# A change to a kernel

A Trainium2 kernel in raw Bass. Each change is traced through the code before it is run; then its result is given, and at the end why.

## The inputs

From the reference program:

~~~python
D_MODEL = 1024
BATCH = 1
SEQ = 512
DEPTH = 2
N_AB_LAYERS = (DEPTH + 1) // 2
N_C_LAYERS = DEPTH // 2
M_HEADS = 4
M_QK_DIM = 64
M_V_DIM = 128
M_CHUNK = 64
GATE_SOFTCAP = 15.0
G_HEADS = 4
G_K_DIM = 128
G_V_DIM = 128
G_CHUNK = 64
SHORT_CONV = 4
C_HEADS = 8
C_K_DIM = D_MODEL // C_HEADS
C_V_DIM = D_MODEL // C_HEADS
C_CHUNK = 32
D_FF = 2816
FFN_CONV = 3
EPS = 1e-6
M_QK = M_HEADS * M_QK_DIM
M_V = M_HEADS * M_V_DIM
G_QK = G_HEADS * G_K_DIM
G_V = G_HEADS * G_V_DIM
AB_SPLITS = (M_QK, M_QK, M_V, M_V, M_HEADS, M_HEADS, G_QK, G_QK, G_V, G_V, G_HEADS, G_HEADS)
AB_SPLIT_IDX = tuple(int(s) for s in np.cumsum(AB_SPLITS)[:-1])
AB_IN = sum(AB_SPLITS)
AB_MIX = M_V + G_V
C_K_TOTAL = C_HEADS * C_K_DIM
C_MIX = C_HEADS * C_V_DIM
C_IN = 2 * C_K_TOTAL + 2 * C_MIX
DEPTH_2 = 1
CHUNK = 64
HEAD_DIM = 64
POOL_WINDOWS = (2, 4, 8, 16)
POOL_WIDTH = D_MODEL // 4
POOL_GROUP = POOL_WIDTH // len(POOL_WINDOWS)
DSA_WIDTH = 3 * D_MODEL // 8
FOX_WIDTH = 3 * D_MODEL // 8
def setup_inputs(seed=0):
    out = dict(first_inputs(seed))
    for name, value in second_inputs(seed + 1).items():
        if name != "x":
            out[name + "_2"] = value
    return out
def setup_inputs(seed=0):
    import zlib
    import numpy as np
    out = dict(_drawn_inputs(seed))
    spreads = {}
    factors = {'norm_g_2': 8.0, 'pool_scale_2': 4.994, 'fox_bf_2': 3.394, 'final_g_2': 2.8}
    for name, (base, spread) in spreads.items():
        noise = np.random.default_rng([zlib.crc32(name.encode()), seed]).standard_normal(out[name].shape)
        drawn = base * np.exp(spread * noise) if base else spread * noise
        out[name] = __import__('jax').numpy.asarray(drawn.astype(out[name].dtype))
    for name, factor in factors.items():
        out[name] = (out[name] * factor).astype(out[name].dtype)
    return out
~~~

## The kernel

This version passes the check below. Parts that the changes do not touch are left out, as marked.

~~~python
from contextlib import ExitStack
import numpy as np
import concourse.bass as bass
from concourse import mybir
from concourse.alu_op_type import AluOpType as ALU
F32 = mybir.dt.float32
F32R = mybir.dt.float32r
U32 = mybir.dt.uint32
ACT = mybir.ActivationFunctionType
AX = mybir.AxisListType.X
P = 128
T = 512
NT = T // P
D = 1024
KD = D // P
FF = 2816
KF = FF // P
EPS = 1e-6
# ... lines 19 to 25 stand in the diff
    CST[_n] = (_at, _w)
    _at += _w
NCST = _at
# ... lines 29 to 42 left out
    def link(self, ins):
        self.n += 1
        ins.then_inc(self.sem, 1)
        self.eng.wait_ge(self.sem, self.base + self.n)
# ... lines 47 to 49 left out
        before, per_step = self.enter
# ... lines 51 to 57 left out
class Core:
    def __init__(self, nc, a):
# ... lines 60 to 68 left out
        self.sq = sb("sq", [P, 2, T], F32)
        self.rstd = sb("rstd", [P, T], F32)
        self.cst = sb("cst_sb", [P, NCST], F32)
        self.col = sb("col_sb", [P, NCOL], F32)
# ... lines 73 to 82 left out
        self.ps = [nc.alloc_psum_tensor(f"bank{i}", [P, T], F32) for i in range(8)]
# ... lines 84 to 107 left out
        high, low = self.ws[s]
# ... lines 109 to 119 left out
    def count(self, slots, split=0, uncounted=0):
# ... lines 121 to 130 left out
    def project(self, out, j, ready=None, first=0, last=KD):
        for m in range(first, last):
            if ready:
                ready(m)
            s = slice(m * P, (m + 1) * P)
            ins = self.product(out, [x[:, s] for x in self.ws[j]], [x[:, m, :] for x in (self.uh, self.ul)], m == 0, m == KD - 1)
        return ins
    def turn(self, out, x):
        for c in range(NT):
            s = slice(c * P, (c + 1) * P)
            ins = self.nc.tensor.transpose(out[:, s], x[:, s], self.c("ident"))
        return ins
# ... lines 143 to 152 left out
    def c(self, name, lo=0, hi=None):
        at, w = CST[name]
        return self.cst[:, at + lo:at + (w if hi is None else hi)]
# ... lines 156 to 158 left out
class Opening:
    def __init__(self, k, tag, gain, slots, turns, tile, product, extra=0, later=False, early=None):
        self.early = early
        self.k, self.gain, self.slots, self.turns, self.tile, self.product, self.extra, self.later = k, gain, slots, turns, tile, product, extra, later
# ... lines 163 to 167 left out
    def high(self, act, m, lo=0, hi=T):
        k = self.k
        k.nc.scalar.activation(k.uh[:, m, lo:hi], k.x[:, m, lo:hi], ACT.Copy, scale=self.gain(m)).then_inc(self.u_high, 1)
    def low(self, dve, m):
        k = self.k
        dve.wait_ge(self.u_high, m + 1 + self.extra)
        k.nc.vector.scalar_tensor_tensor(k.ul[:, m, :], k.x[:, m, :], self.gain(m), k.uh[:, m, :].bitcast(F32), ALU.mult, ALU.subtract).then_inc(self.u_low, 1)
    def square(self, act, m, out):
        k = self.k
        k.nc.scalar.activation(out, k.x[:, m, :], ACT.Square).then_inc(self.squared, 1)
    def gather(self, dve, square, first=1, last=KD):
# ... lines 179 to 207 left out
    def project(self, pe, groups, ones=None):
        k = self.k
        for ms, js in groups:
            for m in ms:
                if m <= self.extra:
                    parts = 1 + self.extra if m == 0 else 1
# ... lines 214 to 343 left out
class KTiles:
# ... lines 345 to 348 left out
        self.pairs, self.split = tiles // 2, k.split
# ... lines 350 to 357 left out
        ins = k.product(k.ps[m][:, :], [x[:, m * P:(m + 1) * P] for x in k.ws[2 + s]], [x[:, :] for x in self.sp2[s]], start, stop)
# ... lines 359 to 364 left out
    def multiply(self, pe, free):
        k, last = self.k, self.tiles - 2
# ... lines 367 to 393 left out
        high, low = self.sp2[s]
        one = lambda x: x.rearrange("p (a t) -> p a t", a=1)
        self.k.nc.vector.tensor_tensor(one(low[:, :]), self.src_tiles[:, bass.ds(n, 1), :], one(high[:, :]).bitcast(F32), ALU.subtract).then_inc(self.src_split, 1)
    def high(self, act):
        k = self.k
        with act.Fori(1, self.pairs) as i:
            for s in range(2):
                k.wait_product(act, 2 * i + s - 2)
                k.split_high(act, 2 + s, i)
                self.src(act, 2 * i + s, s)
    def low(self, dve):
        k = self.k
        with dve.Fori(1, self.pairs) as i:
            for s in range(2):
                k.split_low(dve, 2 + s, 2 * i + s)
                self.rest(dve, 2 * i + s, s)
    def count(self, split):
        self.k.count({2: self.pairs, 3: self.pairs}, split=split, uncounted=2)
class Halves:
    def __init__(self, k, tag, weights, order, heads, ahead=(), own=()):
        self.k, self.weights, self.order, self.ahead = k, weights, order, ahead
# ... lines 415 to 423 left out
    def turn(self, n):
        return n + 2 if n == 7 and self.ahead else n
# ... lines 426 to 435 left out
        high, low = k.ws[s]
# ... lines 437 to 440 left out
    def high(self, act, j):
        k = self.k
        k.nc.scalar.activation(self.u[j][0], k.y[:, self.order[j], :], ACT.Copy).then_inc(self.src_high, 1)
    def low(self, dve, j):
        k = self.k
        dve.wait_ge(self.src_high, j + 1)
        k.nc.vector.tensor_tensor(self.u[j][1], k.y[:, self.order[j], :], self.u[j][0].bitcast(F32), ALU.subtract).then_inc(self.src_split, 1)
# ... lines 448 to 452 left out
        ins = k.product(k.ps[m][:, :], [x[:, c:c + P] for x in k.ws[s]], self.u[j], j == 0, j == KD - 1)
# ... lines 454 to 462 left out
def half_out(k, tag, half, gain_post, gain_next, reload=()):
# ... lines 464 to 469 left out
    parts = [slice(0, T // 2), slice(T // 2, T)]
    def square(m):
        return mx[:, m + 2, :] if 2 <= m < 6 else k.sq[:, m % 2, :]
# ... lines 473 to 567 left out
def half_last(k, half, gain):
# ... lines 569 to 574 left out
    square = lambda m: k.y[:, m, :]
    total = lambda m: k.x[:, m, :] if m < kept else k.ps[m][:, :]
    order = [m for pair in zip(range(kept, KD), list(range(kept)) + [None] * KD) for m in pair if m is not None]
# ... lines 578 to 631 left out
def ffn(k, tag, layer, gain_next, ahead):
# ... lines 633 to 653 left out
    parts = [slice(0, T // 2), slice(T // 2, T)]
# ... lines 655 to 659 left out
    def square(m):
        return mx[:, m + 2, :] if 2 <= m < 6 else k.sq[:, m % 2, :]
    with nc.Block() as block:
# ... lines 663 to 716 left out
        def _(act):
            k.go(first)
            def high(i, s):
                k.wait_product(act, 4 * i + s - 4)
                k.split_high(act, s, i)
            def step(i):
                start, after, last = (isinstance(i, int) and i == x for x in (0, 1, n - 1))
# ... lines 724 to 785 left out
        def _(dve):
            k.go(first)
            ch = Chain(dve, chained)
            def step(i):
                start, after, last = (isinstance(i, int) and i == x for x in (0, 1, n - 1))
# ... lines 791 to 869 left out
def hgrn2(k, weights, half):
# ... lines 871 to 873 left out
    H = HC
    scale = P ** -0.5
# ... lines 876 to 882 left out
    S = sb("c_S", [P, NT - 1, P], F32)
# ... lines 884 to 889 left out
     o_done, osb_ready, osq_ready, nrm_done, rs_ready, y_ready, ch_act, ch_dve) = (sem("c_" + s) for s in (
         "f_taken q_taken g_taken raw_ready v_turned v_ready f_clamped sig_ready ft_ready logf_ready q_ready gate_ready g_ready "
         "kdf_ready e_ready kd_ready qd_ready tr_done kdt_ready kv_done s_ready diff_ready lexp_ready x_ready lv_done at_done "
         "o_done osb_ready osq_ready nrm_done rs_ready y_ready ch_act ch_dve").split())
# ... lines 894 to 905 left out
    def rows(b):
        return P - b if b >= 16 else P
# ... lines 908 to 913 left out
    with nc.Block() as block:
# ... lines 915 to 928 left out
        def _(pe):
            early_products = [(j, m) for j in range(KD - 1) for m in range(4)]
            def project(h, lo, hi):
# ... lines 932 to 940 left out
            def mix(lo, hi):
# ... lines 942 to 1020 left out
        def _(act):
            ch = Chain(act, ch_act)
            def high(h, s):
                k.wait_product(act, 4 * h + s - 4)
                k.split_high(act, s, h)
# ... lines 1026 to 1039 left out
            def silu_gate(h):
                act.wait_ge(g_taken, h + 1)
                if h:
                    act.wait_ge(y_ready, h)
                nc.scalar.activation(gate[:, :], graw[:, :], ACT.Silu).then_inc(gate_ready, 1)
# ... lines 1045 to 1168 left out
        def _(dve):
# ... lines 1170 to 1178 left out
            def low(h, s):
                k.split_low(dve, s, 4 * h + s)
            def take(h, s, out, done):
                k.wait_product(dve, 4 * h + s)
                bank = b_o if h == 1 and s == 0 else k.ps[s]
                nc.vector.tensor_tensor(out[:, :], bank[:, :], k.rn[:, :], ALU.mult).then_inc(done, 1)
# ... lines 1185 to 1196 left out
            def keys(h):
# ... lines 1198 to 1208 left out
                ch.link(nc.vector.tensor_tensor_scan(G[:, :], k.c("reset"), logf[:, :], 0.0, ALU.mult, ALU.add))
# ... lines 1210 to 1224 left out
            def diagonal(h):
                take(h, 3, vraw, raw_ready)
                dve.wait_ge(lv_done, 8 * h + 1)
                nc.vector.tensor_tensor(chunks(at), chunks(b_x0), mask("ident", 0), ALU.mult).then_inc(at_done, 1)
            def state(h):
                dve.wait_ge(e_ready, h + 1)
                dve.wait_ge(kv_done, h + 1)
                ch.link(nc.vector.tensor_copy(S[:, 0, :], b_kv[:, 0:P]))
                ch.link(nc.vector.scalar_tensor_tensor(S[:, 1, :], S[:, 0, :], E[:, 2 * P - 1:2 * P], b_kv[:, P:2 * P], ALU.mult, ALU.add))
                nc.vector.scalar_tensor_tensor(S[:, 2, :], S[:, 1, :], E[:, 3 * P - 1:3 * P], b_kv[:, 2 * P:3 * P], ALU.mult, ALU.add).then_inc(s_ready, 1)
            def out(h):
                dve.wait_ge(osb_ready, h + 1)
                dve.wait_ge(gate_ready, h + 1)
                ch.link(nc.vector.tensor_tensor(gate[:, :], gate[:, :], osb[:, :], ALU.mult))
                dve.wait_ge(rs_ready, h + 1)
                nc.vector.scalar_tensor_tensor(k.y[:, h, :], gate[:, :], k.p("cnorm", h), k.rstd[:, :], ALU.mult, ALU.mult).then_inc(y_ready, 1)
# ... lines 1241 to 1299 left out
HA = 4
CAP = 15.0
@phase
def mlstm(k, weights, ahead):
# ... lines 1304 to 1306 left out
    H = HA
# ... lines 1308 to 1310 left out
    A = sb("decay_rate", [HA, 1], F32)
# ... lines 1312 to 1314 left out
    rows = nc.dram_tensor("row_scratch", (3 * HA, T), F32).ap()
# ... lines 1316 to 1326 left out
    b0, b1, b2, b3, b4, b5, b6, b7 = k.ps
# ... lines 1328 to 1334 left out
     d_masked, st_done, wt_ready, num_done, den_taken, squared, tot_ready, on_scaled, o_turned, y_ready, ch_act, ch_dve, ch_pool) = (sem("m_" + s) for s in (
         "qk_taken og_taken v_taken v_turned v_ready v_ones tapped convolved qk_ready og_clamped og_ready m_spread bcm_ready arg_ready d_ready "
         "d_masked st_done wt_ready num_done den_taken squared tot_ready on_scaled o_turned y_ready ch_act ch_dve ch_pool").split())
    def cs(c):
        return slice(c * P, (c + 1) * P)
# ... lines 1340 to 1345 left out
    with nc.Block() as block:
# ... lines 1347 to 1371 left out
        def _(pe):
            def project(h, s, lo=0, hi=KD):
# ... lines 1374 to 1396 left out
                return nc.tensor.matmul(bank[:, :], k.c("sel", h * P, h * P + P)[0:HA, :], row, start=True, stop=True)
# ... lines 1398 to 1416 left out
            def body(h):
                n, f = h + 1, h + 2
                slots = {H: (0, 1), H + 1: (2, 3)}.get(f, (0, 1, 2))
                units = [(min(f, H), s, m) for s in slots for m in range(KD)]
# ... lines 1421 to 1470 left out
        def _(act):
            ch = Chain(act, ch_act)
            def high(h, s):
                k.wait_product(act, 3 * h + s - 3)
                k.split_high(act, s, h)
            def tap(h):
                act.wait_ge(qk_taken, h + 1)
                nc.scalar.activation(acc[:, :], b_qk(h)[:, :], ACT.Copy, scale=k.p("mconv", 4 * h + 3)).then_inc(tapped, 1)
# ... lines 1479 to 1566 left out
        def _(pool):
            def low(h, s):
                k.split_low(pool, s, 3 * h + s)
            def masked(h):
# ... lines 1571 to 1593 left out
        def _(dve):
            ch = Chain(dve, ch_dve)
            def take(h, s, out, done):
                k.wait_product(dve, 3 * h + s)
                return nc.vector.tensor_tensor(out, (b_qk(h) if s == 0 else k.ps[s])[:, :], k.rn[:, :], ALU.mult).then_inc(done, 1)
# ... lines 1599 to 1609 left out
            def convolve(h):
                dve.wait_ge(tapped, h + 1)
                for t in (2, 1, 0):
                    ins = nc.vector.scalar_tensor_tensor(acc[:, 3 - t:T], b_qk(h)[:, 0:T - 3 + t], k.p("mconv", 4 * h + t), acc[:, 3 - t:T], ALU.mult, ALU.add)
                    if t:
                        ch.link(ins)
                ins.then_inc(convolved, 1)
# ... lines 1617 to 1647 left out
            def out(h):
                dve.wait_ge(o_turned, h + 1)
                dve.wait_ge(og_ready, h + 1)
                nc.vector.scalar_tensor_tensor(k.y[:, h, :], ogs[h % 3], k.p("mnorm", h), b4[:, :], ALU.mult, ALU.mult).then_inc(y_ready, 1)
            def body(h):
# ... lines 1653 to 1675 left out
                if h == 1:
                    dve.wait_ge(gb_in, 32)
                    dve.wait_ge(cols_ready, 1)
                    last = k.bcg[:, 0, :, :].rearrange("p h (c l) -> p h c l", l=P)[:, :, :, P - 1]
# ... lines 1680 to 1716 left out
            nc.vector.tensor_tensor_scan(r_G, k.c("reset")[0:HA, :], r_sp, 0.0, ALU.mult, ALU.add).then_inc(g_rows, 1)
# ... lines 1718 to 1722 left out
def delta(k, weights, out_tiles):
    nc = k.nc
    sem, sb = k.sem, k.sb
    H, NL = HA, len(LEVELS)
    scale = P ** -0.5
    q, kk, v, rk, dec, db, EG, nwT, vn, on, vb, Un = (sb("g_" + s, [P, T], F32) for s in "q k v rk dec db EG nwT vn o vb U_wide".split())
# ... lines 1729 to 1731 left out
    B, HP = 32, P // 2
    Ac, B0, Tc, Uc, Yc = (sb("g_" + s, [P, NT * B], F32) for s in ("A", "B0", "T", "U", "Y"))
    BT = sb("g_BT", [P, 4, NT * B], F32)
    Tn, Y6 = (sb("g_" + s, [P, NT, HP], F32) for s in ("T_wide", "Y_wide"))
    S = sb("g_S", [P, NT - 1, P], F32)
    ss = sb("g_ss", [P, NT], F32)
    epsp = sb("g_eps", [P, 1], F32)
    b0, b1, b2, b3, b4, b5, b6, b7 = k.ps
# ... lines 1740 to 1756 stand in the diff
    y_at = lambda h, l: 6 * h + l
    pairs = [(slice(i, i + B), slice(i + B, i + 2 * B)) for i in (0, 2 * B)]
    col = lambda kind, h, c: k.cols[:, kind, h, c:c + 1]
    def cs(c):
        return slice(c * P, (c + 1) * P)
    def chunks(x, lo=0, n=NT):
        return x[:, lo * P:(lo + n) * P].rearrange("p (c l) -> p c l", l=P)
    def mask(name, lo=0, n=NT):
        return k.c(name, lo, lo + P).rearrange("p (a l) -> p a l", a=1).to_broadcast([P, n, P])
    def c32(c):
        return slice(c * B, (c + 1) * B)
    def rows(r):
        return slice(r * B, (r + 1) * B)
    def small(x):
        return x.rearrange("p (c j) -> p c j", j=B)
    def small_mask(name, l=0):
# ... lines 1773 to 1782 stand in the diff
            more = k.first_loads(sp, [weights[s, :, :] for s in range(4)])
            for n, (s, h) in enumerate(order):
# ... lines 1785 to 1798 left out
        def _(pe):
            def project(s, h, lo, hi):
                for m in range(lo, hi):
                    if m == 0:
# ... lines 1803 to 1812 stand in the diff
                        else:
                            pe.wait_ge(at_ready if s else masked, h)
# ... lines 1815 to 1819 left out
            def turn(bank, x):
                for c in range(NT):
                    ins = nc.tensor.transpose(bank[:, cs(c)], x[:, cs(c)], k.c("ident"))
                return ins
# ... lines 1824 to 1827 left out
            def norms(h):
                bk, bq, _ = banks(h)
                pe.wait_ge(sq_ready, h + 1)
                nc.tensor.matmul(bq[:, :], k.c("ones"), k.sq[:, 0, :], start=True, stop=True)
                nc.tensor.matmul(bk[:, :], k.c("ones"), k.sq[:, 1, :], start=True, stop=True).then_inc(nrm_qk, 1)
            def keys(h):
                bk, bq, bt_ = banks(h)
                pe.wait_ge(qk_ready, h + 1)
# ... lines 1836 to 1842 stand in the diff
                if h == H - 1:
                    pe.wait_ge(s_ready, 3 * H)
# ... lines 1845 to 1855 stand in the diff
                        ins = nc.tensor.matmul(bank[rows(r), c32(c)], lhsT[rows(r), c32(c)], rhs[rows(r), c32(c)],
                                               start=True, stop=True, tile_position=(r * B, r * B))
                return ins
            def level(h, l, fill):
                pe.wait_ge(bt_ready, 4 * h + l)
                pe.wait_ge(t_ready, t_at(h, l - 1))
                blockwise(b4, BT[:, l - 1, :], Tc).then_inc(y_done, 1)
                fill(l, 0)
                pe.wait_ge(y_copied, y_at(h, l))
                if l > 1:
                    pe.wait_ge(u_ready, u_at(h, l - 1))
                else:
                    pe.wait_ge(*((s_ready, 3 * h) if h else (kdb_ready, 1)))
                blockwise(b6, Uc, Yc).then_inc(z_done, 1)
            def level_32(h, fill):
                A = Ats[h % 2]
                pe.wait_ge(t_ready, t_at(h, 4))
# ... lines 1873 to 1879 left out
                pe.wait_ge(u_ready, u_at(h, 4))
                for c in range(NT):
                    for e, o in pairs:
                        if e.start == 0:
                            nc.tensor.matmul(b6[o, c32(c)], Uc[o, c32(c)], Yc[o, c32(c)], start=True, stop=True, tile_position=(o.start, o.start))
                        ins = nc.tensor.matmul(b6[e, c32(c)], Yc[o, c32(c)], Uc[o, c32(c)], start=True, stop=True, tile_position=(o.start, e.start))
# ... lines 1886 to 1898 stand in the diff
                ins.then_inc(z_done, 1)
            def recur(h, fill):
                at, qd, kb, kd = ats[h % 2], qds[h % 2], kbs[h % 2], kds[h % 2]
                pe.wait_ge(u_done, h + 1)
                for c in range(1, NT):
                    ins = nc.tensor.matmul(b4[:, cs(c)], kb[:, cs(c)], Un[:, cs(c)], start=True, stop=True)
                ins.then_inc(w_done, 1)
                pe.wait_ge(qd_ready, h + 1)
                pe.wait_ge(vb_ready, h + 1)
                for c in range(NT):
# ... lines 1909 to 1921 left out
                    if c < NT - 1:
                        nc.tensor.matmul(b6[:, cs(c)], kd[:, cs(c)], vn[:, cs(c)], start=True, stop=True).then_inc(kv_done, 1)
                    ins = nc.tensor.matmul(b7[:, cs(c)], at[:, cs(c)], vn[:, cs(c)], start=c == 0, stop=True)
                ins.then_inc(o_done, 1)
            early_products = [(0, 1), (0, 3), (0, 0), (1, 1), (1, 3), (1, 0), (0, 2), (1, 2), (2, 1), (2, 3), (2, 0), (2, 2)]
            early_products += [(j, m) for j in (3, 4, 5, 6) for m in (1, 3, 0, 2)]
            closing = {(1, 2): 0, (3, 2): 1, (5, 2): 2}
# ... lines 1929 to 1935 stand in the diff
                    if (j, m) in closing:
# ... lines 1937 to 1959 stand in the diff
                fill(1, 1)
                level(h, 2, fill)
                if n == H:
                    turn_o(h - 1)
# ... lines 1964 to 1972 stand in the diff
                if n < H:
# ... lines 1974 to 1984 stand in the diff
            norms(0)
            project(1, 1, 3, KD)
            keys(0)
            project(3, 1, 0, 4)
            for h in range(H):
                body(h)
            mix(19, 28)
            turn_o(H - 1)
            out_tiles.tile(pe, 4, (4, 5, 7))
            pe.wait_ge(y_ready, H)
# ... lines 1995 to 1997 left out
        def _(act):
            ch = Chain(act, ch_act)
            def high(s, h):
                if (s, h) in seq:
                    k.wait_product(act, seq[s, h - 1])
                    k.split_high(act, s, h)
            def tap(h, i):
                act.wait_ge(qk_taken, 2 * h + i + 1)
                if h > 1:
                    act.wait_ge(kk_done, h)
                    act.wait_ge(*((k_turned, h) if i else (qd_ready, h)))
                bank, x = qk1[i] if h == 1 else qk[i]
                nc.scalar.activation(x[:, :], bank[:, :], ACT.Copy, scale=k.p("gconv", 12 * h + 4 * i + 3)).then_inc(qk_tapped, 1)
            def tap_v(h):
                act.wait_ge(v_taken, h + 1)
                if h:
                    act.wait_ge(v_turned, h)
                nc.scalar.activation(v[:, :], b2[:, :], ACT.Copy, scale=k.p("gconv", 12 * h + 11)).then_inc(v_tapped, 1)
            def silu_qk(h, i):
                act.wait_ge(qk_conv, 2 * h + i + 1)
                if h == 1:
# ... lines 2019 to 2034 stand in the diff
                bk, bq, _ = banks(h)
                act.wait_ge(nrm_qk, h + 1)
# ... lines 2037 to 2042 left out
            def decays(h):
                act.wait_ge(arg_ready, h + 1)
                nc.scalar.activation(dec[:, :], dec[:, :], ACT.Exp, scale=-1.0).then_inc(dec_ready, 1)
            def decay_query(h):
                if h:
                    act.wait_ge(qd_ready, h)
                nc.scalar.activation(EG[:, :], k.bcg[:, 0, h, :], ACT.Exp, scale=-1.0).then_inc(eg_ready, 1)
# ... lines 2050 to 2056 stand in the diff
                act.wait_ge(k_turned, h + 1)
                for c in range(NT):
                    nc.scalar.activation(kbs[h % 2][:, cs(c)], b[:, cs(c)], ACT.Copy, scale=col(4, h, c))
                    ins = nc.scalar.activation(kds[h % 2][:, cs(c)], b[:, cs(c)], ACT.Copy, scale=col(3, h, c))
                ins.then_inc(kdb_ready, 1)
            def squares(h):
                act.wait_ge(on_ready, h + 1)
                for c in range(NT):
                    ins = nc.scalar.activation(nwT[:, cs(c)], on[:, cs(c)], ACT.Square, accum_out=ss[:, c:c + 1])
# ... lines 2066 to 2083 left out
            def recur(h):
                n, f = h + 1, h + 2
                act.wait_ge(w_done, h + 1)
                nc.scalar.activation(nwT[:, P:T], b4[:, P:T], ACT.Copy, scale=-1.0).then_inc(nw_ready, 1)
                for c in range(NT):
                    act.wait_ge(vn_done, NT * h + c + 1)
                    nc.scalar.activation(vn[:, cs(c)], b5[:, cs(c)], ACT.Copy).then_inc(vn_ready, 1)
# ... lines 2091 to 2131 stand in the diff
            def last_body(h):
                k.wait_product(act, seq[2, h])
                out_tiles.high(act, 0)
                copy_y(h, 1)
                squares(h - 1)
                normalize(h - 1)
# ... lines 2138 to 2144 stand in the diff
                out_tiles.split_high(act, 1)
                values(h)
                copy_y(h, 4)
# ... lines 2148 to 2153 left out
                act.wait_ge(y_ready, h)
# ... lines 2155 to 2184 left out
        def _(pool):
            ch = Chain(pool, ch_pool)
            def low(s, h):
                if (s, h) in seq:
                    k.split_low(pool, s, seq[s, h])
            def decays(h):
                pool.wait_ge(dec_ready, h + 1)
                ch.link(nc.gpsimd.tensor_tensor(chunks(dec), chunks(dec), mask("upper"), ALU.mult))
                nc.gpsimd.tensor_tensor(db[:, :], dec[:, :], k.bcg[:, 1, h, :], ALU.mult).then_inc(db_ready, 1)
            def decayed(h):
                pool.wait_ge(eg_ready, h + 1)
                pool.wait_ge(qk_ready, h + 1)
                nc.gpsimd.tensor_tensor(qds[h % 2][:, :], q[:, :], EG[:, :], ALU.mult).then_inc(qd_ready, 1)
            def masks(h):
                pool.wait_ge(a_ready, h + 1)
                if h:
# ... lines 2201 to 2223 stand in the diff
            decayed(0)
            for h in range(H):
                body(h)
# ... lines 2227 to 2229 left out
        def _(dve):
            ch = Chain(dve, ch_dve)
            def take(h, i):
                k.wait_product(dve, seq[i, h])
                bank = qk1[i][0] if i < 2 and h == 1 else k.ps[i]
                nc.vector.tensor_tensor(bank[:, :], bank[:, :], k.rn[:, :], ALU.mult).then_inc(qk_taken if i < 2 else v_taken, 1)
            def take_gate(h):
                k.wait_product(dve, seq[3, h])
                nc.vector.tensor_tensor(gates[h % 3][:, :], b3[:, :], k.rn[:, :], ALU.mult).then_inc(gate_taken, 1)
            def convolve(h, i):
# ... lines 2240 to 2250 left out
            def unit(h):
                dve.wait_ge(rqk_ready, h + 1)
                nc.vector.tensor_tensor(kk[:, :], kk[:, :], rk[:, :], ALU.mult)
                nc.vector.tensor_tensor(q[:, :], q[:, :], k.rstd[:, :], ALU.mult).then_inc(qk_ready, 1)
            def scores(h):
# ... lines 2256 to 2259 left out
                nc.vector.tensor_tensor(ats[h % 2][:, :], bq[:, :], dec[:, :], ALU.mult).then_inc(at_ready, 1)
            def first_level(h):
                dve.wait_ge(masked, h + 1)
                if h:
                    dve.wait_ge(bt_ready, 4 * h)
                for r in range(P // B):
                    ins = nc.vector.tensor_copy(small(Ac[rows(r), :]), wide(Ats[h % 2])[rows(r), :, rows(r)])
                ins.then_inc(a_ready, 1)
                dve.wait_ge(a_ready, h + 1)
                nc.vector.tensor_tensor(small(B0[:, :]), small(Ac[:, :]), small_mask("small_levels"), ALU.mult).then_inc(b0_ready, 1)
                dve.wait_ge(b0_ready, h + 1)
                nc.vector.tensor_tensor(small(Uc[:, :]), small_mask("small_ident"), small(B0[:, :]), ALU.subtract).then_inc(u_first, 1)
                dve.wait_ge(u_first, h + 1)
                nc.vector.transpose(Tc[:, :], Uc[:, :]).then_inc(t_ready, 1)
            def level(h, l):
                dve.wait_ge(z_done, y_at(h, l))
                if l < 5:
                    dve.wait_ge(t_ready, t_at(h, l - 1))
                    nc.vector.tensor_tensor(Tc[:, :], Tc[:, :], b6[:, 0:NT * B], ALU.subtract).then_inc(t_ready, 1)
                    dve.wait_ge(t_ready, t_at(h, l))
# ... lines 2280 to 2294 stand in the diff
                dve.wait_ge(kv_done, 3 * h + c + 1)
                if c == 0:
                    nc.vector.tensor_copy(S[:, 0, :], b6[:, cs(0)]).then_inc(s_ready, 1)
                else:
                    dve.wait_ge(s_ready, 3 * h + c)
                    nc.vector.scalar_tensor_tensor(S[:, c, :], S[:, c - 1, :], col(5, h, c), b6[:, cs(c)], ALU.mult, ALU.add).then_inc(s_ready, 1)
            def out(h):
                dve.wait_ge(o_turned, h + 1)
                dve.wait_ge(gate_done, h + 1)
# ... lines 2304 to 2334 stand in the diff
            def last_body(h):
                out_tiles.low(dve, 0)
                take(h, 2)
                level(h, 1)
                convolve(h, 2)
# ... lines 2340 to 2379 left out
HI, DI = 8, 32
# ... lines 2381 to 2386 left out
def shared_inputs(k, weights, pool_w, ahead):
    nc = k.nc
    sem, sb = k.sem, k.sb
    rows = sb("s_rows", [HI, 4, T], F32)
# ... lines 2391 to 2399 left out
    gate_taken, pg_taken = sem("s_gate_taken"), sem("s_pg_taken")
# ... lines 2401 to 2407 left out
    def order(p):
# ... lines 2409 to 2429 left out
    with nc.Block() as block:
# ... lines 2431 to 2442 left out
        def _(pe):
            def project(lo, hi):
# ... lines 2445 to 2478 left out
            def high(n):
                if n >= 4:
                    k.wait_product(act, n - 4)
                k.split_high(act, slot(n), n // 4 if n < NW + 4 else 3)
# ... lines 2483 to 2510 left out
        def _(dve):
            ch = Chain(dve, ch_dve)
            def take(n, out, done=bank_free):
                k.wait_product(dve, n)
                nc.vector.tensor_tensor(out, k.ps[order(n)[0]][:, :], k.rn[:, :], ALU.mult).then_inc(done, 1)
# ... lines 2516 to 2581 left out
def attention(k, fox_weights, dsa_weights, half):
# ... lines 2583 to 2596 left out
    (v_turned, v_copied, gate_done, st_done, logits_ready, max_ready, exp_done, inverted, p_ready, turned, pt_ready, pv_done, y_ready, masked) = (
        sem(f"a_{s}") for s in (
            "v_turned v_copied gate_done st_done logits_ready max_ready exp_done inverted p_ready turned pt_ready pv_done y_ready masked").split())
# ... lines 2600 to 2605 left out
    with nc.Block() as block:
# ... lines 2607 to 2623 left out
        def _(pe):
            def project(i, lo, hi):
# ... lines 2626 to 2645 left out
            def turn(i, n):
# ... lines 2647 to 2666 left out
            def mix(lo, hi):
# ... lines 2668 to 2708 left out
        def _(act):
            def high(i, s):
                k.wait_product(act, 4 * i + s - 4)
                k.split_high(act, s, i)
# ... lines 2713 to 2718 left out
            def body(i):
# ... lines 2720 to 2728 left out
                def turn(n):
                    t = items[n][1]
                    act.wait_ge(turned, NI * i + n + 1)
                    if i or n >= 2:
                        act.wait_ge(pv_done, NI * i + n - 1)
                    nc.scalar.activation(PT[:, n % 2, 0:(t + 1) * P], b_t[:, 0:(t + 1) * P], ACT.Copy).then_inc(pt_ready, 1)
# ... lines 2735 to 2785 left out
        def _(dve):
            raws = (qs, ks, (graw, graw), (vraw, vraw))
            def take(i, s):
# ... lines 2789 to 2797 left out
            def out(i):
                dve.wait_ge(pv_done, NI * i + NI)
                if i:
                    dve.wait_ge(gate_done, i)
                nc.vector.tensor_tensor(y_tile(i), gates[i % 2][:, :], b_o[:, :], ALU.mult).then_inc(y_ready, 1)
# ... lines 2803 to 2843 left out
def program(nc, a):
# ... lines 2845 to 2850 left out
    with ExitStack() as s:
        k.bcg = s.enter_context(nc.sbuf_tensor("delta_bc", [P, 2, HA, T], F32))
        k.cols = s.enter_context(nc.sbuf_tensor("gate_cols", [P, 6, HA, NT], F32))
# ... lines 2854 to 2870 left out
        own = [tuple(s.enter_context(nc.sbuf_tensor(f"mix{j}_{n}", [P, T], F32R))[:, :] for n in ("high", "low")) for j in range(5)]
# ... lines 2872 to 2874 left out
def constants():
    i = np.arange(P)
    s, l = i[:, None], i[None, :]
    parts = {
# ... lines 2879 to 2884 left out
        "sel": np.repeat(s == np.arange(6)[None, :], P, 1),
        "reset": np.broadcast_to((np.arange(T) % P != 0).astype(np.float32), (P, T)),
        "rcount": np.concatenate([1.0 / np.minimum(np.arange(T)[None, :] + 1, np.where(i < 64, a, b)[:, None]) for a, b in ((2, 4), (8, 16))], 1),
    }
# ... lines 2889 to 2894 stand in the diff
        v = v.reshape(-1, P)
        return v.T
# ... lines 2897 to 2904 left out
    parts = {
# ... lines 2906 to 2917 left out
def halves(w, order=range(KD)):
# ... lines 2919 to 2930 left out
    for i, lo in enumerate((1536, 1540, 3592, 3596)):
# ... lines 2932 to 2939 left out
def layout_2(d):
# ... lines 2941 to 2950 left out
    pairs = lambda names: tiles(np.concatenate([part[n][:, P * i:P * i + P] for i in range(3) for n in names], 1))
# ... lines 2952 to 2969 left out
~~~

## The check

Each version is built for the chip and then run in the instruction-level simulator with its race detector on. The run must end, and the outputs must be finite and agree with the reference within bounds. A version can fail by a data race, a semaphore race, a deadlock, NaN or inf, wrong values, a read of memory that it has not written, or a refusal by the build. The simulator fills memory that was never written with NaN and refuses most reads of bytes that still belong to an earlier tile.

## Change 1, to the kernel above

~~~diff
--- before.py
+++ after.py
@@ -19,7 +19,7 @@
 BIG = 1e30
 LEVELS = [1 << n for n in range(7)]
 _CST = [("ident", P), ("ones", P), ("upper", P), ("causal", P), ("chunkdiag", P), ("levels", P * len(LEVELS)),
-        ("reset", T), ("rcount", 2 * T), ("sel", 6 * P), ("small_levels", 32 * 5), ("small_ident", 32)]
+        ("reset", T), ("rcount", 2 * T), ("sel", 6 * P), ("small_levels", 32 * 5), ("small_ident", 32), ("diag", P)]
 CST = {}
 _at = 0
 for _n, _w in _CST:
@@ -1740,17 +1740,17 @@
     qk = ((b0, q), (b1, kk))
     qk1 = ((b7, on), (b0, vn))
     (eps_set, qk_taken, v_taken, gate_taken, qk_tapped, v_tapped, qk_conv, v_conv, v_silu, gate_done, sq_ready, nrm_qk, rqk_ready, qk_ready,
-     k_turned, v_turned, kdb_ready, vb_ready, kk_done, arg_ready, dec_ready, eg_ready, masked, at_ready, db_ready, qd_ready, t_ready, bt_ready, u_first, u_ready, a_ready, b0_ready, nat_ready, u_done, zeroed,
+     k_turned, v_turned, kdb_ready, vb_ready, kk_done, arg_ready, dec_ready, eg_ready, masked, at_ready, db_ready, qd_ready, t_ready, bt_ready, u_first, u_ready, a_ready, b0_ready, nat_ready, qk_silu, u_done, wide_set,
      y_done, y_copied, z_done, w_done, nw_ready, vn_done, vn_ready, kv_done, s_ready, o_done, on_ready, on_scaled, o_turned, y_ready,
      ch_act, ch_dve, ch_pool) = (sem("g_" + s) for s in (
          "eps_set qk_taken v_taken gate_taken qk_tapped v_tapped qk_conv v_conv v_silu gate_done sq_ready nrm_qk rqk_ready qk_ready "
-         "k_turned v_turned kdb_ready vb_ready kk_done arg_ready dec_ready eg_ready masked at_ready db_ready qd_ready t_ready bt_ready u_first u_ready a_ready b0_ready nat_ready u_done zeroed "
+         "k_turned v_turned kdb_ready vb_ready kk_done arg_ready dec_ready eg_ready masked at_ready db_ready qd_ready t_ready bt_ready u_first u_ready a_ready b0_ready nat_ready qk_silu u_done wide_set "
          "y_done y_copied z_done w_done nw_ready vn_done vn_ready kv_done s_ready o_done on_ready on_scaled o_turned y_ready "
          "ch_act ch_dve ch_pool").split())
     k.clear_retired()
-    order = [(0, 0), (1, 0), (2, 0), (3, 0), (0, 1), (1, 1)]
-    for h in range(H):
-        order += [(s, g) for s, g in ((3, h + 1), (0, h + 2), (1, h + 2), (2, h + 1)) if g < H]
+    order = [(0, 0), (1, 0), (2, 0), (3, 0), (0, 1), (1, 1), (3, 1), (2, 1), (0, 2)]
+    for f in range(2, H):
+        order += [(s, g) for s, g in ((1, f), (3, f), (2, f), (0, f + 1)) if g < H]
     seq = {tile: n for n, tile in enumerate(order)}
     t_at = lambda h, l: 5 * h + l + 1
     u_at = lambda h, l: 4 * h + l
@@ -1773,10 +1773,14 @@
         return k.c(name, l * B, l * B + B).rearrange("p (a j) -> p a j", a=1).to_broadcast([P, NT, B])
     def wide(x):
         return x[:, :].rearrange("p (c l) -> p c l", l=P)
+    def spread(x, n=P):
+        return x[0:n, :].rearrange("p (c a j) -> p c a j", a=1, j=B).to_broadcast([n, NT, n // B, B])
+    def diagonal(n=P):
+        return k.c("diag")[0:n, 0:n].rearrange("p (c a j) -> p c a j", c=1, j=B).to_broadcast([n, NT, n // B, B])
     def b_out(h):
         return b3 if h < H - 2 else b0 if h < H - 1 else b6
     def banks(h):
-        return (b4, b5, b6) if h == 0 else (b0, b1, b2)
+        return (b4, b5, b6) if h == 0 else (b0, b1, b3)
     with nc.Block() as block:
         @block.sync
         def _(sp):
@@ -1803,10 +1807,12 @@
                         k.wait_split(pe, seq[s, h])
                         if s == 3:
                             pe.wait_ge(gate_taken, h)
+                            if h >= 2:
+                                pe.wait_ge(kdb_ready, h)
                             if h >= 3:
                                 pe.wait_ge(y_ready, h - 2)
                         elif s == 2:
-                            pe.wait_ge(kdb_ready, h + 1)
+                            pe.wait_ge(v_conv, h)
                         elif h == 1:
                             if s:
                                 pe.wait_ge(qk_conv, 1)
@@ -1836,7 +1842,7 @@
                 four(bk, kk, kk)
                 four(bq, kk, q).then_inc(kk_done, 1)
                 if h:
-                    pe.wait_ge(vb_ready, h)
+                    pe.wait_ge(gate_taken, h + 1)
                 turn(bt_, kk).then_inc(k_turned, 1)
             def turn_o(h):
                 pe.wait_ge(on_scaled, h + 1)
@@ -1845,11 +1851,12 @@
                 elif h == H - 2:
                     pe.wait_ge(masked, H)
                 else:
-                    pe.wait_ge(gate_taken, h + 3)
+                    pe.wait_ge(kdb_ready, h + 3)
                 turn(b_out(h), on).then_inc(o_turned, 1)
             def turn_v(h):
                 pe.wait_ge(v_silu, h + 1)
-                turn(b2, v).then_inc(v_turned, 1)
+                pe.wait_ge(at_ready, h + 1)
+                turn(b5, v).then_inc(v_turned, 1)
             def blockwise(bank, lhsT, rhs):
                 for c in range(NT):
                     for r in range(P // B):
@@ -1886,13 +1893,14 @@
                 ins.then_inc(z_done, 1)
             def level_64(h, fill):
                 A = Ats[h % 2]
-                pe.wait_ge(nat_ready, h + 1)
+                pe.wait_ge(nat_ready, 2 * h + 1)
                 for c in range(NT):
                     ins = nc.tensor.matmul(b4[HP:P, c * HP:c * HP + HP], A[0:HP, c * P + HP:c * P + P], Tn[0:HP, c, :],
                                            start=True, stop=True, tile_position=(0, HP))
                 ins.then_inc(y_done, 1)
                 fill(6, 0)
                 pe.wait_ge(y_copied, y_at(h, 6))
+                pe.wait_ge(nat_ready, 2 * h + 2)
                 for c in range(NT):
                     ins = nc.tensor.matmul(b6[0:HP, c * HP:c * HP + HP], Y6[HP:P, c, :], Un[HP:P, c * P + HP:c * P + P],
                                            start=True, stop=True, tile_position=(HP, 0))
@@ -1929,7 +1937,7 @@
             def mix(lo, hi):
                 for j, m in early_products[lo:hi]:
                     if j == 0:
-                        pe.wait_ge(*((y_ready, H - 1), (at_ready, H), (vb_ready, H), (gate_taken, H))[m])
+                        pe.wait_ge(*((y_ready, H - 1), (at_ready, H), (v_conv, H), (kdb_ready, H))[m])
                         if m == 3:
                             pe.wait_ge(y_ready, H - 2)
                     ins = out_tiles.product(pe, j, m)
@@ -1937,23 +1945,35 @@
                         ins.then_inc(k.proj_done, 1)
             def body(h):
                 n, f = h + 1, h + 2
-                gate_slots = [(1, 0), (2, 0), (3, 0), (4, 0)] if n == 1 else [(1, 0), (1, 1), (2, 0), (2, 1), (3, 0), (4, 0), (5, 0), (6, 0)]
-                chunk_units = [(s, g, m) for s, g in ((0, f), (1, f), (2, n)) for m in range(KD)]
+                units = [(s, n, m) for s in (3, 2) for m in range(KD)]
+                slots = {(1, 0): 1, (1, 1): 1, (2, 0): 2, (2, 1): 1, (3, 0): 1, (3, 1): 1, (4, 0): 1, (5, 1): 2, (6, 0): 1, (6, 1): 1}
+                if h == 0:
+                    units, slots[2, 0] = units[4:], 1
+                chunk_units = [(s, f, m) for s in (0, 1) for m in range(KD)]
+                def give(n):
+                    for s, g, m in units[:n]:
+                        project(s, g, m, m + 1)
+                    del units[:n]
                 def fill(l, i):
                     if n == H and (l, i) > (1, 0):
                         lo = 2 * l + i - 3
                         mix(lo, lo + 1)
-                    if n < H and (l, i) in gate_slots:
-                        lo = gate_slots.index((l, i)) + KD - len(gate_slots)
-                        project(3, n, lo, lo + 1)
+                    if n < H:
+                        give(slots.get((l, i), 0))
+                    if n < H and (l, i) == (5, 0):
+                        norms(n)
                 def fill_chunk(c):
-                    if f < H:
-                        for s, g, m in chunk_units[6 * c:6 * c + 6]:
+                    if n == H:
+                        mix(11 + 2 * c, 13 + 2 * c)
+                    elif f == H:
+                        give(1)
+                    elif c == 0:
+                        give(len(units))
+                    else:
+                        for s, g, m in chunk_units[5 * c - 5:5 * c if c < 3 else None]:
                             project(s, g, m, m + 1)
-                    elif n < H:
-                        project(2, n, 2 * c, 2 * c + 2)
-                    else:
-                        mix(11 + 2 * c, 13 + 2 * c)
+                    if n < H and c == 0:
+                        keys(n)
                     if c == 2 and 0 < h < H - 1:
                         turn_o(h - 1)
                 level(h, 1, fill)
@@ -1964,9 +1984,7 @@
                 fill(2, 1)
                 level(h, 3, fill)
                 fill(3, 1)
-                if n < H:
-                    norms(n)
-                else:
+                if n == H:
                     turn_v(h)
                 level(h, 4, fill)
                 fill(4, 1)
@@ -1974,11 +1992,8 @@
                     turn_v(h)
                 level_32(h, fill)
                 fill(5, 1)
-                pe.wait_ge(zeroed, 2)
                 level_64(h, fill)
                 fill(6, 1)
-                if n < H:
-                    keys(n)
                 recur(h, fill_chunk)
             project(0, 1, 0, KD)
             project(1, 1, 0, 3)
@@ -2019,16 +2034,21 @@
                     act.wait_ge(kk_done, 1)
                     act.wait_ge(*((k_turned, 1) if i else (qd_ready, 1)))
                 x = (qk1 if h == 1 else qk)[i][1]
-                ch.link(nc.scalar.activation(qk[i][1][:, :], x[:, :], ACT.Silu))
+                ins = nc.scalar.activation(qk[i][1][:, :], x[:, :], ACT.Silu)
+                if h:
+                    ins.then_inc(qk_silu, 1)
+                else:
+                    ch.link(ins)
             def square_qk(h, i):
                 ins = nc.scalar.activation(k.sq[:, i, :], qk[i][1][:, :], ACT.Square)
                 if i:
                     ins.then_inc(sq_ready, 1)
-            def silu_gv(h):
+            def silu_gate(h):
                 if h > 2:
                     act.wait_ge(y_ready, h - 2)
                 act.wait_ge(gate_taken, h + 1)
                 nc.scalar.activation(gates[h % 3][:, :], gates[h % 3][:, :], ACT.Silu).then_inc(gate_done, 1)
+            def silu_v(h):
                 act.wait_ge(v_conv, h + 1)
                 nc.scalar.activation(v[:, :], v[:, :], ACT.Silu).then_inc(v_silu, 1)
             def roots(h):
@@ -2050,7 +2070,7 @@
             def values(h):
                 act.wait_ge(v_turned, h + 1)
                 for c in range(NT):
-                    ins = nc.scalar.activation(vb[:, cs(c)], b2[:, cs(c)], ACT.Copy, scale=col(2, h, c))
+                    ins = nc.scalar.activation(vb[:, cs(c)], b5[:, cs(c)], ACT.Copy, scale=col(2, h, c))
                 ins.then_inc(vb_ready, 1)
             def keys(h):
                 b = banks(h)[2]
@@ -2091,41 +2111,54 @@
                     if n == H:
                         continue
                     if c == 0:
+                        if f < H:
+                            tap_v(n)
                         keys(n)
                     if c == 1:
-                        if f < H:
-                            high(2, n)
+                        high(3, f)
                         if h:
                             normalize(h - 1)
+                    if c == 2:
                         if f < H:
                             tap(f, 0)
-                    if c == 2:
-                        high(3, f)
-                        if f < H:
-                            tap(f, 1)
-                        else:
+                        high(2, f)
+                        if f == H:
                             out_tiles.split_high(act, 0)
+                    if c == 3:
+                        high(0, f + 1)
             def body(h):
                 n, f = h + 1, h + 2
                 copy_y(h, 1)
-                tap_v(h)
-                silu_qk(n, 0)
+                if h:
+                    tap(n, 1)
+                    silu_gate(h)
+                else:
+                    high(2, 1)
+                    tap_v(0)
+                    silu_qk(1, 0)
                 copy_y(h, 2)
-                silu_qk(n, 1)
-                square_qk(n, 0)
+                if h:
+                    silu_v(h)
+                    silu_qk(n, 0)
+                else:
+                    silu_qk(1, 1)
+                    silu_gate(0)
                 copy_y(h, 3)
-                square_qk(n, 1)
-                silu_gv(h)
+                if h:
+                    silu_qk(n, 1)
+                else:
+                    silu_v(0)
                 nc.scalar.preload_act_table_set(LNEXP)
                 copy_y(h, 4)
                 decays(n)
-                roots(n)
                 copy_y(h, 5)
                 values(h)
-                high(*((0, f) if f < H else (2, n)))
+                if h == 0:
+                    high(0, 2)
+                roots(n)
                 copy_y(h, 6)
+                high(1, f)
                 decay_query(n)
-                high(1, f)
                 if h:
                     squares(h - 1)
                 recur(h)
@@ -2138,7 +2171,8 @@
                 tap_v(h)
                 copy_y(h, 2)
                 out_tiles.high(act, 1)
-                silu_gv(h)
+                silu_gate(h)
+                silu_v(h)
                 copy_y(h, 3)
                 nc.scalar.preload_act_table_set(LNEXP)
                 out_tiles.high(act, 2)
@@ -2201,23 +2235,33 @@
                     pool.wait_ge(y_done, y_at(h - 1, 4))
                 for l in range(1, 5):
                     nc.gpsimd.tensor_tensor(small(BT[:, l - 1, :]), small(Ac[:, :]), small_mask("small_levels", l), ALU.mult).then_inc(bt_ready, 1)
+            def square(h, i):
+                pool.wait_ge(qk_silu, 2 * (h - 1) + i + 1)
+                pool.wait_ge(nrm_qk, h)
+                x = qk[i][1]
+                ins = nc.gpsimd.tensor_tensor(k.sq[:, i, :], x[:, :], x[:, :], ALU.mult)
+                if i:
+                    ins.then_inc(sq_ready, 1)
             def body(h):
                 n, f = h + 1, h + 2
+                if h == 0:
+                    low(2, 1)
                 if n < H:
+                    square(n, 0)
+                    square(n, 1)
                     decays(n)
-                low(*((0, f) if f < H else (2, n)))
+                if h == 0:
+                    low(0, 2)
+                low(1, f)
                 if n < H:
                     decayed(n)
-                low(1, f)
+                low(3, f)
                 if n < H:
                     masks(n)
-                if f < H:
-                    low(2, n)
-                low(3, f)
+                low(2, f)
+                low(0, f + 1)
                 if n == H - 1:
                     out_tiles.split_low(pool, 0)
-            nc.gpsimd.memset(Un[:, :], 0.0).then_inc(zeroed, 1)
-            nc.gpsimd.memset(Tn[:, :, :], 0.0).then_inc(zeroed, 1)
             low(3, 1)
             decays(0)
             masks(0)
@@ -2280,15 +2324,14 @@
                     nc.vector.transpose(Uc[:, :], Tc[:, :]).then_inc(u_ready, 1)
                 if l == 4:
                     dve.wait_ge(u_ready, u_at(h, 4))
-                    dve.wait_ge(zeroed, 2)
-                    for r in range(P // B):
-                        nc.vector.tensor_copy(wide(Un)[rows(r), :, rows(r)], small(Uc[rows(r), :]))
-                    for r in range(HP // B):
-                        nc.vector.tensor_copy(Tn[rows(r), :, rows(r)], small(Tc[rows(r), :]))
+                    nc.vector.tensor_tensor(Tn[0:HP, :, :].rearrange("p c (a j) -> p c a j", j=B), spread(Tc, HP), diagonal(HP), ALU.mult)
+                    nc.vector.tensor_tensor(Un[:, :].rearrange("p (c a j) -> p c a j", a=P // B, j=B), spread(Uc), diagonal(), ALU.mult).then_inc(wide_set, 1)
                 if l == 5:
+                    dve.wait_ge(wide_set, h + 1)
+                    nc.vector.tensor_scalar(Tn[B:HP, :, 0:B], small(b6[B:HP, 0:NT * B]), -1.0, None, ALU.mult).then_inc(nat_ready, 1)
                     for e, o in pairs:
-                        nc.vector.tensor_scalar(wide(Un)[e, :, o], small(b6[e, 0:NT * B]), -1.0, None, ALU.mult)
-                    nc.vector.tensor_scalar(Tn[B:HP, :, 0:B], small(b6[B:HP, 0:NT * B]), -1.0, None, ALU.mult).then_inc(nat_ready, 1)
+                        ins = nc.vector.tensor_scalar(wide(Un)[e, :, o], small(b6[e, 0:NT * B]), -1.0, None, ALU.mult)
+                    ins.then_inc(nat_ready, 1)
                 if l == 6:
                     nc.vector.tensor_scalar(wide(Un)[0:HP, :, HP:P], b6[0:HP, 0:NT * HP].rearrange("p (c j) -> p c j", j=HP), -1.0, None, ALU.mult).then_inc(u_done, 1)
             def state(h, c):
@@ -2304,31 +2347,33 @@
                 nc.vector.scalar_tensor_tensor(k.y[:, HA + h, :], gates[h % 3][:, :], k.p("gnorm", h), b_out(h)[:, :], ALU.mult, ALU.mult).then_inc(y_ready, 1)
             def body(h):
                 n, f = h + 1, h + 2
-                take(h, 2)
+                last = (n, 1) if h else (0, 2)
+                take(*last)
                 level(h, 1)
-                convolve(h, 2)
+                convolve(*last)
                 level(h, 2)
                 decays(n)
                 level(h, 3)
                 level(h, 4)
-                unit(n)
                 level(h, 5)
                 take_gate(n)
                 level(h, 6)
+                unit(n)
+                if f < H:
+                    take(n, 2)
+                state(h, 0)
                 scores(n)
+                if f < H:
+                    convolve(n, 2)
+                state(h, 1)
                 first_level(n)
-                state(h, 0)
                 if f < H:
                     take(f, 0)
-                state(h, 1)
+                state(h, 2)
+                if h:
+                    out(h - 1)
                 if f < H:
                     convolve(f, 0)
-                    take(f, 1)
-                state(h, 2)
-                if h:
-                    out(h - 1)
-                if f < H:
-                    convolve(f, 1)
                 if h:
                     dve.wait_ge(o_turned, h)
                 copy_out(h)
@@ -2889,6 +2934,7 @@
     j = 32 * (s // 32) + np.arange(32)[None, :]
     parts["small_levels"] = np.concatenate([parts["levels"][s, P * n + j] for n in range(5)], 1)
     parts["small_ident"] = s == j
+    parts["diag"] = s // 32 == l // 32
     return np.concatenate([np.asarray(parts[n], np.float32) for n, _ in _CST], 1)
 def columns(d):
     def fold(v):
~~~

### Trace

1. Hunks in order.
 - `_CST` gains `("diag", P)`.
 - Semaphore `zeroed` goes; `qk_silu` and `wide_set` come. `order` is rewritten.
 - `spread` and `diagonal` views are new; `banks(h>=1)` takes b3 instead of b2.
 - PE waits change in `project`, `keys`, `turn_o`, `turn_v` (now b5), `level_64` and `mix`. The schedules in `body`, `fill` and `fill_chunk` are new.
 - ACT: `silu_qk` increments `qk_silu`, `silu_gv` is split, `values` reads b5, `recur` and `body` are reordered.
 - Pool: `square` is new, the memsets go, the `low` calls are reordered.
 - DVE: the widening of Tn and Un changes, `nat_ready` rises twice per head, `body` is reordered.
 - `constants` adds `diag`.

2. Is the tile order the same everywhere? As (s,g), `order` is (0,0)(1,0)(2,0)(3,0)(0,1)(1,1)(3,1)(2,1)(0,2)(1,2)(3,2)(2,2)(0,3)(1,3)(3,3)(2,3), 16 tiles.
 - PE, h=0: 12 units remain, (3,1) m 4..7 then (2,1). The slots sum to 11 and `give(len(units))` takes 1. Chunks c=1,2,3 take 5, 5 and 6 of (0,2),(1,2).
 - PE, h=1: 16 units, 12 by slots and 4 at c=0, then (0,3),(1,3).
 - PE, h=2: 12 plus four `give(1)`, 16.
 - Pool: (3,1)(2,1)(0,2)(1,2)(3,2)(2,2)(0,3), then (1,3)(3,3)(2,3). ACT's printed `high` calls run the same way. All agree.

3. Do `take` counts hold? `qk_taken` follows (0,0)(0,1)(1,0)(1,1), then (2,0) in body 0, (2,1) and (3,0) in body 1, (3,1) in body 2. `tap(n,1)` waits for 2n+2, and `take(n,1)` opens that DVE body. For v: (0,2) and then `take(1,2)` in body 0, `take(2,2)` in body 1, `take(3,2)` in `last_body`. `tap_v` runs for 0 and 1 in body 0, for 2 in `recur(1)` and for 3 in `last_body`. Each tile is taken and tapped once.

4. Bank b2 now holds only v until `mix` writes its m=2 products. `project(2,n)` waits `v_conv >= n`, so the convolution of head n-1 has read b2. `values` reads b5 now, so `vb_ready` need not guard b2. `mix` m=2 waits `v_conv` 4. Covered.

5. Bank b5 receives `turn(b5, v)`. With h=0 it held q scores; `at_ready >= 1` comes after `scores(0)` reads bq. With h>=1 it held the recurrence result, read by ACT for `vn_ready`; PE's later `vn` products imply that read, though their exact wait is among the omitted lines. `recur(h)` rewrites b5 only after `pe.wait_ge(vb_ready, h + 1)`, hence after ACT's `values`. This orders both sides.

6. Bank b3 has four users.
 - `turn(b3, kk)` for n=1 waits `gate_taken` 2.
 - `project(3,2)` waits `kdb_ready` 2, after ACT's `keys(1)` reads it.
 - `keys(2)` waits `gate_taken` 3. `turn_o(0)` at h=1, c=2 waits `kdb_ready` 3.
 - `project(3,3)` waits `kdb_ready` 3 and `y_ready` 1.
 - `keys(3)` waits `gate_taken` 4, and `turn_o(1)` waits `kdb_ready` 4.
 - `mix` m=3 waits `kdb_ready` 4 and `y_ready` 2.
 No two-engine access to b3 is left unordered.

7. Banks b0 and b1: does `norms(n)` at (5,0) overwrite unread q or k products? It waits `sq_ready` n+1, which needs Pool's squares, these need `qk_silu` 2n, and that needs `qk_conv`. So both convolutions have read them. `project(0,2)` waits `masked` 2 and `project(1,2)` waits `at_ready` 2, after the scores were read. Closed.

8. Pool's `square(n,i)` writes `k.sq`. The previous reader is `norms(n-1)`; `nrm_qk >= n` is on its last matmul. The input comes from ACT with `qk_silu >= 2(n-1)+i+1`: 1 and 2 for n=1, 5 and 6 for n=3. `sq_ready` is on the second Pool op only, but each core takes its share in order and completion joins all eight, so the first square is in. Operands are SBUF, legal for Pool. `unit(n)` overwrites q and kk only after `rqk_ready`, which follows `norms(n)` and so the squares.

9. Does body 0 deadlock around `norms`, `roots`, `unit` and `keys`?
 - PE runs `norms(1)` inside `level_32` before `y_copied` for level 5. It needs ACT's `silu_qk(1,1)`, which precedes ACT's `copy_y(0,3)`.
 - ACT: `copy_y(0,5)`, `values(0)` (PE's `turn_v` precedes `level_32`), `high(0,2)`, `roots(1)`, `copy_y(0,6)`.
 - DVE runs `level(0,6)`, then `unit(1)`. PE's `keys(1)` sits in chunk 0 after (2,1) completes.
 - `take(1,2)` needs that product only. ACT's `tap_v(1)` needs the take; ACT's `keys(1)` follows.
 The chain runs forward.

10. Is ACT's `tap(f,0)` at c=2 circular? It needs `take(f,0)`, which stands before `state(h,2)` and after `first_level(n)`. The product (0,f) ends in chunk 2, whose units need `masked` and `at_ready` from `scores(n)`, already passed. ACT issues `vn` for c=2 first. `qd_ready >= f` needs Pool `decayed(n)`, whose `low(1,f)` and `eg_ready` come from ACT before `recur`. `out(h-1)` after `state(h,2)` needs `turn_o` in chunk 2, and `normalize` stands at c=1. The `high(0,3)` at c=3 waits for (0,2), completed in chunk 2. No cycle in printed lines.

11. The memsets are gone, so who fills Tn and Un? `spread(Tc, HP)` is [64,4,2,32] and `diagonal(HP)` [64,4,2,32], giving Tn's 64 columns per chunk. For Un both are [128,4,4,32], all 512 columns. A block survives where `s // 32 == l // 32`; others become 0 times a finite value. Inputs start at partition 0 and have three free dims. Tc and Uc are final after `t_ready` and `u_ready`. Every read byte is written each head.

12. Overlap of writes: the level-5 blocks land on those zeros, and `dve.wait_ge(wide_set, h + 1)` precedes them; the level-6 block comes later, behind the same wait. `nat_ready` is 2h+1 after Tn and 2h+2 after Un. PE reads Tn at the first and, before reading Un and rewriting b6, waits the second. For h=3 these are 7 and 8. The earlier head's readers of Un are finished before this head's level-4 `z_done`.

13. `diag` is set in `parts` before the concatenation over `_CST`, 128 wide, and costs 512 bytes per partition. The total cannot be formed. ACT's `silu_v` and `silu_gate` each run once per head, before `turn_v` and `out`.

14. Weighing: the riskiest new access is the k transpose in b3 between gate tiles and output turns. It is closed by `pe.wait_ge(gate_taken, h + 1)` and the two `kdb_ready` waits. What remains uncertain is in omitted waits and the unseen SBUF total. A clean run is expected.

Verdict before the run: it passes the check (chance of passing: 82 in 100).

### Result

The version passed the check. It also gave the right result on a Trainium2 chip.

## Why change 1 passed

A near version failed with a data race:

~~~text
RaceCondition: Single-core race (core 0)
WRITE(g_T_wide) without proper synchronization with prior op WRITE(g_T_wide) which is DVE instruction #194, but this WRITE is only synchronized with DVE instructions through #193.
Prior Instruction I-3474 : DVE TensorTensor wait:S[g_u_ready]>=4 out=[dt.float32@g_T_wide_set:[[256, 64], [1, 256]]] in=[dt.float32@g_T_set:[[128, 64], [32, 4], [0, 2], [1, 32]], dt.float32@cst_sb_set+4032:[[4160, 64], [0, 4], [1, 64]]] op=AluOpType.mult 
[cut]
~~~

From that version to this one:

~~~diff
--- before.py
+++ after.py
@@ -1741,9 +1741,9 @@
     qk1 = ((b7, on), (b0, vn))
     (eps_set, qk_taken, v_taken, gate_taken, qk_tapped, v_tapped, qk_conv, v_conv, v_silu, gate_done, sq_ready, nrm_qk, rqk_ready, qk_ready,
-     k_turned, v_turned, kdb_ready, vb_ready, kk_done, arg_ready, dec_ready, eg_ready, masked, at_ready, db_ready, qd_ready, t_ready, bt_ready, u_first, u_ready, a_ready, b0_ready, nat_ready, qk_silu, u_done,
+     k_turned, v_turned, kdb_ready, vb_ready, kk_done, arg_ready, dec_ready, eg_ready, masked, at_ready, db_ready, qd_ready, t_ready, bt_ready, u_first, u_ready, a_ready, b0_ready, nat_ready, qk_silu, u_done, wide_set,
      y_done, y_copied, z_done, w_done, nw_ready, vn_done, vn_ready, kv_done, s_ready, o_done, on_ready, on_scaled, o_turned, y_ready,
      ch_act, ch_dve, ch_pool) = (sem("g_" + s) for s in (
          "eps_set qk_taken v_taken gate_taken qk_tapped v_tapped qk_conv v_conv v_silu gate_done sq_ready nrm_qk rqk_ready qk_ready "
-         "k_turned v_turned kdb_ready vb_ready kk_done arg_ready dec_ready eg_ready masked at_ready db_ready qd_ready t_ready bt_ready u_first u_ready a_ready b0_ready nat_ready qk_silu u_done "
+         "k_turned v_turned kdb_ready vb_ready kk_done arg_ready dec_ready eg_ready masked at_ready db_ready qd_ready t_ready bt_ready u_first u_ready a_ready b0_ready nat_ready qk_silu u_done wide_set "
          "y_done y_copied z_done w_done nw_ready vn_done vn_ready kv_done s_ready o_done on_ready on_scaled o_turned y_ready "
          "ch_act ch_dve ch_pool").split())
@@ -2326,11 +2326,11 @@
                     dve.wait_ge(u_ready, u_at(h, 4))
                     nc.vector.tensor_tensor(Tn[0:HP, :, :].rearrange("p c (a j) -> p c a j", j=B), spread(Tc, HP), diagonal(HP), ALU.mult)
-                    nc.vector.tensor_tensor(Un[:, :].rearrange("p (c a j) -> p c a j", a=P // B, j=B), spread(Uc), diagonal(), ALU.mult)
+                    nc.vector.tensor_tensor(Un[:, :].rearrange("p (c a j) -> p c a j", a=P // B, j=B), spread(Uc), diagonal(), ALU.mult).then_inc(wide_set, 1)
                 if l == 5:
+                    dve.wait_ge(wide_set, h + 1)
                     nc.vector.tensor_scalar(Tn[B:HP, :, 0:B], small(b6[B:HP, 0:NT * B]), -1.0, None, ALU.mult).then_inc(nat_ready, 1)
-                    for e, o in pairs[::-1]:
+                    for e, o in pairs:
                         ins = nc.vector.tensor_scalar(wide(Un)[e, :, o], small(b6[e, 0:NT * B]), -1.0, None, ALU.mult)
-                        if e.start:
-                            ins.then_inc(nat_ready, 1)
+                    ins.then_inc(nat_ready, 1)
                 if l == 6:
                     nc.vector.tensor_scalar(wide(Un)[0:HP, :, HP:P], b6[0:HP, 0:NT * HP].rearrange("p (c j) -> p c j", j=HP), -1.0, None, ALU.mult).then_inc(u_done, 1)
~~~

The riskiest place is the widening of `Tn` and `Un`. The earlier kernel zeroed them by memset and at `l == 4` copied only diagonal blocks. At `l == 5` it wrote other blocks, so consecutive DVE writes shared no bytes.

The change multiplies by `diagonal`, so `l == 4` writes all of `Tn[0:HP]` and all of `Un`, zeros included. The `l == 5` writes to `Tn[B:HP, :, 0:B]` and `wide(Un)[e, :, o]` now land on those zeros. If the order failed, a zero could replace a computed block.

The line that orders them is `dve.wait_ge(wide_set, h + 1)`, raised once per head by the `Un` multiply, which follows the `Tn` multiply.

The near version lacked both. Its message names a write of `g_T_wide` against the earlier TensorTensor write, output `[256, 64], [1, 256]`: the `Tn` multiply, DVE #194, with synchronization only through #193. The later write is cut from the message; it is likely the `Tn` `tensor_scalar`, the first write at `l == 5`.

The deciding rule comes from the message: overlapping DVE writes need a completion wait or an explicit drain between them. The skill page on VectorE says that DRAIN is no data-visibility fence, but measures only read-after-write. The near version on a chip: not run.

The trace in hindsight. Step 12 decided it, building on the shapes in step 11: it saw that the level-5 blocks land on freshly written zeros and named the `wide_set` wait. The recount agrees: 16 tiles, slots summing to 11 and 12, and `nat_ready` 7 and 8 for the last head.

Step 5 rested on an omitted `vn` wait, step 9 on omitted lines around the `fill` call in `level_32`, and step 13 left the SBUF total open. The pass settles that the build found space and that the simulated run met no race or cycle there. The chip run gave the right result.

To carry over. When block copies into a pre-zeroed tile become one full-width write, check every later partial write to it on the same engine: blocks that were disjoint now overlap and need a wait on the full write's completion or an explicit drain.
